# A change to a kernel

A Trainium2 kernel in raw Bass. Each change is traced through the code before it is run; then its result is given, and at the end why.

## The inputs

From the reference program:

~~~python
D_MODEL = 1024
BATCH = 1
SEQ = 1024
DEPTH = 1
DEC_BATCH = 1
DEC_SEQ = 512
PAST_LEN = 128
D_MIX = D_MODEL
HEAD_DIM = 64
CONV_W = 3 * D_MIX // 8
FOURIER_W = D_MIX // 4
SGU_W = D_MIX - CONV_W - FOURIER_W
CONV_HEADS = CONV_W // HEAD_DIM
FOURIER_GROUPS = FOURIER_W // HEAD_DIM
SGU_HEADS = SGU_W // HEAD_DIM
CONV_K = 3
CHUNK = 128
IN_W = 3 * CONV_W + FOURIER_W + 2 * SGU_W
SPLITS = (CONV_W, 2 * CONV_W, 3 * CONV_W, 3 * CONV_W + FOURIER_W, 3 * CONV_W + FOURIER_W + SGU_W)
N_EXPERTS = 16
CAPACITY_FACTOR = 2
D_EXPERT = D_MODEL
N_MOD = 6
EPS = 1e-6
kernel_name = 'hybrid_parallel_conv_fourier_sgu_ec_moe_encoder'
_drawn_inputs = setup_inputs
def setup_inputs(seed: int = 0) -> dict:
    key = jax.random.key(seed)
    ks = jax.random.split(key, 24)
    nrm = jax.random.normal
    f32 = jnp.float32
    return {
        'x_prompt': nrm(ks[0], (BATCH, SEQ, D_MODEL), f32),
        'x_sample': nrm(ks[1], (DEC_BATCH, DEC_SEQ, D_MODEL), f32),
        'c_prompt': nrm(ks[2], (BATCH, D_MODEL), f32),
        'c_sample': nrm(ks[3], (DEC_BATCH, D_MODEL), f32),
        'w_ada': nrm(ks[4], (DEPTH, D_MODEL, N_MOD * D_MODEL), f32) * (0.5 * D_MODEL ** -0.5),
        'b_ada': nrm(ks[5], (DEPTH, N_MOD * D_MODEL), f32) * 0.02,
        'g_mix': 1.0 + 0.02 * nrm(ks[6], (DEPTH, D_MODEL), f32),
        'w_in': nrm(ks[7], (DEPTH, D_MODEL, IN_W), f32) * D_MODEL ** -0.5,
        'conv_w': nrm(ks[8], (DEPTH, CONV_K, CONV_W), f32) * CONV_K ** -0.5,
        'g_sgu': 1.0 + 0.02 * nrm(ks[9], (DEPTH, SGU_W), f32),
        'w_spatial': nrm(ks[10], (DEPTH, SGU_HEADS, CHUNK, CHUNK), f32) * CHUNK ** -0.5,
        'b_spatial': 1.0 + 0.02 * nrm(ks[11], (DEPTH, SGU_HEADS, CHUNK), f32),
        'g_grp': 1.0 + 0.02 * nrm(ks[12], (DEPTH, D_MIX), f32),
        'w_out': nrm(ks[13], (DEPTH, D_MIX, D_MODEL), f32) * D_MIX ** -0.5,
        'g_ffn': 1.0 + 0.02 * nrm(ks[14], (DEPTH, D_MODEL), f32),
        'w_router': nrm(ks[15], (DEPTH, D_MODEL, N_EXPERTS), f32) * D_MODEL ** -0.5,
        'w_gate': nrm(ks[16], (DEPTH, N_EXPERTS, D_MODEL, D_EXPERT), f32) * D_MODEL ** -0.5,
        'w_up': nrm(ks[17], (DEPTH, N_EXPERTS, D_MODEL, D_EXPERT), f32) * D_MODEL ** -0.5,
        'w_down': nrm(ks[18], (DEPTH, N_EXPERTS, D_EXPERT, D_MODEL), f32) * D_EXPERT ** -0.5,
        'g_final': 1.0 + 0.02 * nrm(ks[19], (D_MODEL,), f32),
    }
def setup_inputs(seed=0):
    import zlib
    import numpy as np
    out = dict(_drawn_inputs(seed))
    spreads = {}
    factors = {'g_mix': 5.952,
     'g_sgu': 8.0,
     'b_spatial': 8.0,
     'g_grp': 8.0,
     'g_ffn': 8.0,
     'g_final': 2.829}
    for name, (base, spread) in spreads.items():
        noise = np.random.default_rng([zlib.crc32(name.encode()), seed]).standard_normal(out[name].shape)
        drawn = base * np.exp(spread * noise) if base else spread * noise
        out[name] = __import__('jax').numpy.asarray(drawn.astype(out[name].dtype))
    for name, factor in factors.items():
        out[name] = (out[name] * factor).astype(out[name].dtype)
    return out
~~~

## The kernel

This version passes the check below. Parts that the changes do not touch are left out, as marked.

~~~python
import numpy as np
import concourse.bass as bass
from concourse import mybir
P = 128
D = 1024
KB = D // P
W = (1024, 512)
BASE = (0, W[0])
TOK = sum(W)
NT = TOK // P
GT = 4
GW = GT * P
NG = tuple(w // GW for w in W)
TL = tuple(w // P for w in W)
T0 = (0, TL[0])
CONV_W, FOUR_W, SGU_W = 384, 256, 384
HD = 64
# ... lines 18 to 21 left out
NE = 16
CAP_P, CAP_S = 2 * W[0] // NE, 2 * W[1] // NE
CAP = CAP_P + CAP_S
CAPS = (CAP_P, CAP_S)
# ... lines 26 to 31 left out
SPL = 6
FB = D // P
N_EARLY = 2
FIN_GROUPS = ((0, 2), (2, 5), (5, 8), (8, 12))
F32, F32R, U32 = mybir.dt.float32, mybir.dt.float32r, mybir.dt.uint32
ACT = mybir.ActivationFunctionType
ALU = mybir.AluOpType
# ... lines 39 to 45 stand in the diff
    out, blocks, ada = [], 0, 0
    for i in range(3):
        out += [("zc", i), ("za", i), ("zb", i)]
    out += [("zv", 0), ("zv", 1), ("vt", 0), ("zv", 2), ("vt", 1), ("zf", 0), ("vt", 2), ("zf", 1), ("zu", 0),
            ("ab", 0), ("zu", 1), ("zu", 2)]
    if s:
        return out
    mixed = []
    for step in out:
        mixed.append(step)
        if step[0] in COL:
            blocks += 1
            for _ in range(0 if blocks < 3 else 2 if blocks < 17 else 4):
                mixed.append(("ada", ada))
                ada += 1
    assert ada == N_ADA * KB
    return mixed
FIRST = (("zc", 0), ("za", 0))
def weight_stream():
    out = []
    for s in range(2):
        for kind, i in z_steps(s):
# ... lines 68 to 77 left out
def bank_events():
# ... lines 79 to 86 left out
    def x_blocks(s, g, first, end):
        for b in range(first, end):
            job("hT", s, g, b)
    def router_blocks(s, t):
        for half in range(2):
# ... lines 92 to 112 left out
    for s in range(2):
        for n, (kind, i) in enumerate(z_steps(s)):
# ... lines 115 to 136 left out
            if s and n == AFF_STEP:
                for g in range(NG[0]):
                    job("aff", 0, g)
# ... lines 140 to 142 left out
        for name in ("even", "odd"):
            for fb in range(2):
                opened(name, s, fb)
            for fb in range(2):
                filled(name, s, fb)
        for t in range(TL[s]):
            if t >= 2:
# ... lines 150 to 156 stand in the diff
                    opened("out", s, t, k, h)
                for h in range(2):
                    filled("out", s, t, k, h)
            if t == 0:
                job("ssq", s)
            if t >= 2:
                job("lg", s, t - 2)
# ... lines 164 to 177 left out
    for g in range(NG[1]):
        job("aff", 1, g)
# ... lines 180 to 197 left out
    home, before, user, now_open, left = {}, {}, {}, set(), {b: -1 for b in range(8)}
# ... lines 199 to 215 left out
        half = s // 2
# ... lines 217 to 228 left out
def encoder_kernel(nc, a, y_p, y_s):
    K = 1024
    base = (nc.sbuf_base + 63) // 64 * 64
    def at(name, offset, shape, dt=F32):
        return nc.alloc_sbuf_tensor_at(name, [P] + shape, dt, offset=base + int(offset))
    def pair(name, offsets, shape, dt=F32):
        return [at(f"{name}{s}", offsets[s] * K, shape(W[s]), dt) for s in range(2)]
    hT = pair("hT", (0, 32), lambda w: [2, KB, w], F32R)
    Yhl = pair("Yhl", (0, 32), lambda w: [w // GW, KB, 2, GW], F32R)
# ... lines 238 to 244 left out
    xg = pair("xg", (128, 0), lambda w: [w // GW, GT, D])
    ht_a = [[at(f"ht_a{s}{n}", o * K, [GW]) for n, o in enumerate(offs)] for s, offs in enumerate(((160, 162), (176, 178)))]
    ht_d = [[at(f"ht_d{s}{n}", o * K, [GW]) for n, o in enumerate(offs)] for s, offs in enumerate(((164, 166), (196, 162)))]
# ... lines 248 to 252 left out
    vF = pair("vF", (150, 92), lambda w: [2, GW])
# ... lines 254 to 256 left out
    AB = pair("AB", (168, 168), lambda w: [w // P, 2, 2, P])
    SQ = [pair(f"SQ{k}_", o, lambda w: [w]) for k, o in enumerate(((160, 164), (176, 172), (168, 168)))]
    sqt = [pair(f"sqt{k}_", o, lambda w: [w]) for k, o in enumerate(((164, 166), (180, 174), (172, 170)))]
    wraw = at("wraw", 184 * K, [RS, D])
    svt = at("svt", 196 * K, [GW])
# ... lines 262 to 267 left out
    xr = at("xr", 64 * K, [2, D])
    x2 = at("x2", 72 * K, [2, D])
    h2 = at("h2", 80 * K, [GT, D])
    L = [at("L0", 160 * K, [TL[0], NE]), at("L1", 162 * K, [TL[1], NE])]
    idxu = at("idxu", 160.5 * K, [P], U32)
    lgT = at("lgT", 161 * K, [P])
    vals = at("vals", 161.5 * K, [P])
# ... lines 275 to 281 stand in the diff
    xT = at("xT", 40 * K, [KB, 2 * CAP], F32R)
    hid = at("hid", 52 * K, [FB, 2 * CAP], F32R)
    whi = at("whi", 64 * K, [SPL, KB * CW], F32R)
    wlo = at("wlo", 112 * K, [SPL, KB * CW], F32R)
    gu_l = at("gu_l", 160 * K, [2, 2, CAP])
    gu = at("gu", 163 * K, [2, 2, CAP])
    sg = at("sg", 166 * K, [2, CAP])
# ... lines 289 to 293 left out
    fin = [at(f"fin{t}", o * K, [D]) for t, o in enumerate((32, 36, 0, 4, 8, 12, 16, 20, 24, 28, 64, 68))]
# ... lines 295 to 347 left out
    home, before = bank_plan(events)
# ... lines 349 to 352 left out
    for who in ("act", "dve", "dve_sums", "dve_mod"):
        nth |= {k: n + 1 for n, k in enumerate(k for k in drains if drainer[k] == who)}
# ... lines 355 to 361 left out
    def bank(*key):
        return ps[:, home[key], :]
# ... lines 364 to 417 left out
    sel_ready, wrt_in, exp_in, exp_out, aff_ready, topk_ready, routed = sems(
# ... lines 419 to 449 left out
    with nc.Block() as block:
        @block.sync
        def _(sp):
# ... lines 453 to 568 left out
        def _(pool):
# ... lines 570 to 600 left out
            def scatter(e, copies):
# ... lines 602 to 606 left out
                pool.indirect_dma_start(acc_d, bass.IndirectOffsetOnAxis(ap=iscat[:, 0:1], axis=0), ye[:, 0, :],
                                        None, compute_op=ALU.add).then_inc(scattered, 16)
                pool.indirect_dma_start(acc_d, bass.IndirectOffsetOnAxis(ap=iscat[0:CAP_S, 1:2], axis=0),
                                        ye[0:CAP_S, 1, :], None, compute_op=ALU.add).then_inc(scattered, 16)
# ... lines 611 to 639 left out
            pool.indirect_dma_start(accg[0:CAP_S, 1, :], None, acc_d,
                                    bass.IndirectOffsetOnAxis(ap=iscat[0:CAP_S, 1:2], axis=0)).then_inc(accg_in, 16)
# ... lines 642 to 646 left out
            pool.indirect_dma_start(y_s[0], bass.IndirectOffsetOnAxis(ap=rowy[0:CAP_S, 0:1], axis=0),
                                    ye[0:CAP_S, 1, :], None).then_inc(rows_out, 16)
        @block.scalar
        def _(act):
            n_step, n_split = [0], [0]
            def step(ins):
                ins.then_inc(act_step, 1)
                n_step[0] += 1
            def after_step():
                act.wait_ge(act_step, n_step[0])
            def drain(ins, *key):
                assert drainer[key] == "act"
                ins.then_inc(drained["act"], 1)
# ... lines 660 to 672 left out
            def split_ahead(chunks):
                last = ring_n[chunks[-1]] + SR - 1
                end = len(ring) if ring_n[chunks[0]] >= first_s else first_s
# ... lines 676 to 701 left out
            def hT_drains(s, g, pairs):
                act.wait_ge(gsm_ready, 2 if pairs.stop <= 2 else 4)
                cols = slice(GW * g, GW * (g + 1))
                for i in pairs:
# ... lines 706 to 713 left out
                    drain(act.activation(hT[s][:, 0, 2 * i, cols], tmp, ACT.Copy), "hT", s, g, 2 * i)
                    act.wait_ge(ht_mod, n + 1)
                    act.activation(hT[s][:, 0, 2 * i + 1, cols], ht_d[s][n % 2][:, :], ACT.Copy).then_inc(hT_hi, 1)
            def mixers(s):
# ... lines 718 to 721 left out
                for n, (kind, i) in enumerate(z_steps(s)):
# ... lines 723 to 729 left out
                    for g in range(NG[s]):
                        cols = slice(GW * g, GW * (g + 1))
                        if kind == "zc":
# ... lines 733 to 735 left out
                            drain(act.activation(zc_sb[s][:, cols], bank("zc", s, i, g), ACT.Copy), "zc", s, i, g)
                        if kind == "zf":
                            wait_filled(act, "zf", s, i, g)
                            drain(act.activation(zfT[s][:, i, cols], bank("zf", s, i, g), ACT.Copy), "zf", s, i, g)
                        if kind == "zu":
# ... lines 741 to 744 left out
                            drain(act.activation(Y[s][:, 5 + i, cols], bank("zu", s, i, g), ACT.Gelu_apprx_tanh),
                                  "zu", s, i, g)
                        if kind == "zv":
# ... lines 748 to 751 left out
                            drain(act.activation(vF[s][:, m % 2, :], bank("zv", s, i, g), ACT.Gelu_apprx_tanh),
# ... lines 753 to 755 left out
                    if kind == "ab":
# ... lines 757 to 759 left out
                        for t in range(1, TL[s], 2):
                            wait_filled(act, "ab", s, t)
                            drain(act.activation(AB[s][:, t, :, :, :].rearrange("p a b c -> p (a b c)"),
# ... lines 763 to 773 left out
            def mixers_end(s):
# ... lines 775 to 792 left out
                for fb in range(2):
                    wait_filled(act, "even", s, fb)
                    drain(act.activation(Y[s][:, 3 + fb, half:2 * half], bank("even", s, fb)[:, 0:half], ACT.Copy),
# ... lines 796 to 806 left out
            def h2T_drain(s, t):
                wait_filled(act, "h2T", s, t, 0)
                wait_h2t_free(act, s, t)
                drain(act.activation(h2T[:, 0:GT, :].rearrange("p b n -> p (b n)"), bank("h2T", s, t, 0), ACT.Copy),
                      "h2T", s, t, 0)
            def lg_drain(s, t):
                wait_filled(act, "lg", s, t)
                wait_lgt_free(act, s, t)
                drain(act.activation(lgT[:, :], bank("lg", s, t)[:, 0:P], ACT.Copy), "lg", s, t)
            def residual(s):
                for t in range(TL[s]):
# ... lines 818 to 820 left out
                    for h in range(2):
# ... lines 822 to 824 left out
                        drain(act.activation(x2[:, tt % 2, GW * h:GW * (h + 1)], bank("out", s, t, 0, h), ACT.Copy,
# ... lines 826 to 890 left out
            def final_rsqrt(n):
                first, end = FIN_GROUPS[n]
                act.wait_ge(var_f, n + 1)
                act.activation(rsf[:, first:end], rsf[:, first:end], ACT.Sqrt).then_inc(std_f, 1)
# ... lines 895 to 942 left out
        def _(pe):
# ... lines 944 to 950 left out
            def fill(ins, *key):
                assert events[order[0]] == ("fill", key), (key, events[order[0]])
                order[0] += 1
                ins.then_inc(bank_filled, 1)
            def mm(out, lhsT, rhs, start, stop):
                return pe.matmul(out, lhsT, rhs, start=start, stop=stop, skip_group_check=True)
            def ada_mix(half):
                open_bank("adam", half)
                for k in range(KB):
                    pe.wait_ge(ada_in[KB * half + k], 16)
                    for j in range(4):
                        ins = mm(ada_bank("adam", half)[32 * j:32 * (j + 1), :], silw[:, k, :],
# ... lines 963 to 971 left out
            def ada(c):
# ... lines 973 to 977 left out
                for j in range(4):
                    ins = mm(ada_bank("ada", n)[32 * j:32 * (j + 1), :], silw[:, k, :],
# ... lines 980 to 982 left out
                    if k < KB - 1:
                        ins.then_inc(ada_used, 1)
# ... lines 985 to 997 left out
            def z_first(s, g, i):
# ... lines 999 to 1002 left out
                for k in (2 * i, 2 * i + 1):
                    for kind, b in FIRST:
# ... lines 1005 to 1007 left out
                        for w, h in ((0, 0), (0, 1), (1, 0)):
                            ins = mm(bank(kind, s, b, g), slot_of(c)[:, w, P * k:P * (k + 1)],
# ... lines 1010 to 1012 left out
            def w_in_block(s, kind, i):
# ... lines 1014 to 1016 left out
                for k in range(KB):
                    cols = slice(P * k, P * (k + 1))
                    for w, h in ((0, 0), (0, 1), (1, 0)):
                        for g in range(NG[s]):
                            last = k == KB - 1 and w == 1
                            ins = mm(out[g], slot_of(c)[:, w, cols], hT[s][:, h, k, GW * g:GW * (g + 1)],
# ... lines 1023 to 1025 left out
            def mixers(s):
                for i in range(KB // 2):
                    wait_pair(s, NG[s] - 1, i)
                for n, (kind, i) in enumerate(z_steps(s)):
# ... lines 1030 to 1042 left out
                    else:
                        wait_drained(pe, "zf", s, 1, NG[s] - 1)
                        for t in range(TL[s]):
                            half = TL[s] // 2
                            first = 2 * P * (t % half) + t // half
                            out = open_bank("ab", s, t)
                            for fb in range(2):
                                ins = pe.matmul(out[:, 2 * P * fb:2 * P * (fb + 1)],
# ... lines 1051 to 1061 left out
            def gating(s):
                pe.wait_ge(v_ready, T0[s] + TL[s])
                wait_drained(pe, "wsp", 1)
                for i in range(3):
                    for g in range(NG[s]):
                        out = open_bank("sv", s, i, g)
                        for t in range(GT):
                            for q in range(2):
                                h = 2 * i + q
                                ins = pe.matmul(out[HD * q:HD * (q + 1), P * t:P * (t + 1)],
# ... lines 1072 to 1074 left out
            def sequence_dft(s):
# ... lines 1076 to 1078 left out
                for par, name in enumerate(("even", "odd")):
                    out = [open_bank(name, s, fb) for fb in range(2)]
                    for m in range(tiles * par, tiles * (par + 1)):
# ... lines 1082 to 1084 left out
                        for fb in range(2):
                            for ab in range(2):
                                ins = mm(out[fb][:, 0:half], AB[s][:, m, fb, ab, :],
# ... lines 1088 to 1091 left out
                        if not last:
                            ins.then_inc(dft_used, 1)
            def w_out_tile(s, t):
                tile = slice(P * (t % GT), P * (t % GT + 1))
                for k in NORMS:
# ... lines 1097 to 1102 left out
                    for b in blocks:
                        for y, w in ((0, 0), (0, 1), (1, 0)):
                            for h in range(2):
                                last = b == blocks[-1] and y == 1
                                ins = mm(out[h], Yhl[s][:, t // GT, b, y, tile], wo[:, b, w, GW * h:GW * (h + 1)],
# ... lines 1108 to 1118 left out
            def router_logits(s, t):
                out = open_bank("lg", s, t)
                pe.wait_ge(wrt_in, 16)
                for half in range(2):
                    wait_drained(pe, "h2T", s, t, half)
                    for j in range(GT):
                        ins = mm(out[32 * j:32 * (j + 1), 0:P], silw[:, GT * half + j, :], h2T[:, GT * half + j, :],
# ... lines 1126 to 1139 left out
            def index_columns(s):
                pe.wait_ge(topk_ready, s + 1)
                out = open_bank("idx", s)
                cap = CAPS[s]
                pe.transpose(out[0:cap, 0:NE], vals[0:NE, 0:cap], ident[0:NE, 0:NE])
                fill(pe.transpose(out[:, NE:2 * NE], idxf[0:NE, 0:P], ident[0:NE, 0:NE]), "idx", s)
# ... lines 1146 to 1150 left out
            for n, heads in enumerate((range(4), range(4, N_SGU))):
                out = open_bank("wsp", n)
                for i, h in enumerate(heads):
# ... lines 1154 to 1174 left out
            z_first(0, 1, 3)
            for s in range(2):
                mixers(s)
                gating(s)
                sequence_dft(s)
                for t in range(TL[s]):
                    if t >= 2:
# ... lines 1182 to 1188 stand in the diff
                        pe.wait_ge(sq_added, 5 * (s + 1))
                        pe.wait_ge(ones_set, 1)
                        out = open_bank("ssq", s)
                        for n in range(3 * TL[s]):
                            ins = pe.matmul(out[:, n:n + 1], SQ[n % 3][s][:, P * (n // 3):P * (n // 3 + 1)], ones[:, :],
                                            start=True, stop=True)
                        fill(ins, "ssq", s)
# ... lines 1196 to 1212 left out
            def tokens(e):
                pe.wait_ge(xe_in, e * 32 + 32)
                for k in range(4):
                    for i in range(2):
                        cols = slice(P * (k + 4 * i), P * (k + 4 * i + 1))
                        pe.transpose(ps[:, k, CAP * i:CAP * i + CAP_P], xe[:, 0, cols], ident[:, :])
                    both = ps[:, k, 0:2 * CAP].rearrange("p (a n) -> p a n", a=2)[:, :, CAP_P:CAP]
                    pe.transpose(both, xe[:, 1, P * k:P * (k + 1)], ident[:, :]).then_inc(t_filled, 1)
            def product(out, slot, f):
                for k in range(KB):
                    w = slice(CW * k + P * (f % 2), CW * k + P * (f % 2) + P)
# ... lines 1224 to 1277 left out
        def _(dve):
            n_step, n_split = [0], [0]
            def step(ins):
                ins.then_inc(dve_step, 1)
                n_step[0] += 1
            def after_step():
                dve.wait_ge(dve_step, n_step[0])
            def drain(ins, *key):
                ins.then_inc(drained[drainer[key]], 1)
            def split_lo(c):
                dve.wait_ge(ws_hi, split_n[c] + 1)
                pair_of = wo[:, c[1], :, :] if c[0] == "wo" else slot_of(c)
                dve.tensor_tensor(pair_of[:, 1, :], wraw[:, raw_n[c] % RS, :], pair_of[:, 0, :].bitcast(F32),
                                  ALU.subtract).then_inc(ws_lo, 1)
            def split_ahead(chunks):
                last = ring_n[chunks[-1]] + SR - 1
                end = len(ring) if ring_n[chunks[0]] >= first_s else first_s
# ... lines 1295 to 1299 left out
            for j in (2, 3):
                after_step()
                ins = dve.tensor_tensor(sel[:, :], sel[:, :], ident[:, 32 * j:32 * j + NE], ALU.add)
                step(ins) if j < 3 else ins.then_inc(sel_ready, 1)
            wait_filled(dve, "vec")
            drain(dve.tensor_copy(VT[:, :], bank("vec")[:, 0:V_N]), "vec")
            def ada_drain(n):
# ... lines 1307 to 1310 left out
                drain(dve.tensor_tensor(cols, ada_bank("ada", n), brow_r[:, n, :], ALU.add), "ada", n)
            def x_norm(s, g):
# ... lines 1313 to 1315 left out
                dve.tensor_scalar(r, ssx[:, tt:tt + GT], 1.0 / D, EPS, ALU.mult, ALU.add).then_inc(var_x, 1)
# ... lines 1317 to 1319 left out
                for t in range(GT):
                    x = xg[s][:, g, t, :]
                    dve.tensor_scalar(x, x, rsx[:, tt + t:tt + t + 1], None, ALU.mult).then_inc(xn_ready, 1)
            def hT_drains(s, g, pairs):
                cols = slice(GW * g, GW * (g + 1))
                for i in pairs:
# ... lines 1326 to 1328 left out
                    dve.tensor_scalar(tmp, bank("hT", s, g, b), scale_of(s, b), shift_of(s, b),
                                      ALU.mult, ALU.add).then_inc(ht_mod, 1)
                    wait_drained(dve, "hT", s, g, b - 1)
                    dve.tensor_tensor(hT[s][:, 1, b - 1, cols], ht_a[s][n % 2][:, :],
                                      hT[s][:, 0, b - 1, cols].bitcast(F32), ALU.subtract).then_inc(hT_lo, 1)
                    dve.wait_ge(hT_hi, n + 1)
                    drain(dve.tensor_tensor(hT[s][:, 1, b, cols], tmp, hT[s][:, 0, b, cols].bitcast(F32),
# ... lines 1336 to 1344 left out
            def ab_and_v(s):
# ... lines 1346 to 1353 left out
                dve.tensor_scalar(r, r, 1.0 / SGU_W, EPS, ALU.mult, ALU.add).then_inc(var_v, 1)
                for t in range(0, TL[s], 2):
                    wait_filled(dve, "ab", s, t)
                    drain(dve.tensor_copy(AB[s][:, t, :, :, :].rearrange("p a b c -> p (a b c)"), bank("ab", s, t)),
# ... lines 1358 to 1361 left out
                for t in range(TL[s]):
                    dve.tensor_scalar(v[s][:, t, :], v[s][:, t, :], r[:, t:t + 1], None, ALU.mult).then_inc(v_ready, 1)
            def mixers(s, between):
# ... lines 1365 to 1371 left out
                for n, (kind, i) in enumerate(z_steps(s)):
# ... lines 1373 to 1377 left out
                    for g in range(NG[s]):
                        cols = slice(GW * g, GW * (g + 1))
                        if kind == "za":
                            wait_filled(dve, "za", s, i, g)
                            wait_drained(dve, "zc", s, i, g)
                            drain(dve.tensor_tensor(a_pad[s][:, 1 + GW * g:1 + GW * (g + 1)], bank("za", s, i, g),
                                                    zc_sb[s][:, cols], ALU.mult), "za", s, i, g)
                        if kind == "zb":
                            wait_filled(dve, "zb", s, i, g)
                            drain(dve.tensor_tensor(Y[s][:, i, cols], bank("zb", s, i, g), cv[s][:, cols], ALU.mult),
                                  "zb", s, i, g)
                        if kind == "vt":
                            wait_filled(dve, "vt", s, i, g)
                            drain(dve.tensor_copy(v[s][:, GT * g:GT * (g + 1), P * i:P * (i + 1)],
# ... lines 1392 to 1401 left out
            def gating(s):
                dve.wait_ge(bsp_in, 16 * N_SGU)
                wait_drained(dve, "ada", N_ADA - 1)
                for i in range(3):
                    for g in range(NG[s]):
                        cols = slice(GW * g, GW * (g + 1))
# ... lines 1408 to 1410 left out
                        step(dve.scalar_tensor_tensor(
                            out=svt[:, :].rearrange("p (a n) -> p a n", a=GT),
                            in0=bank("sv", s, i, g).rearrange("p (a n) -> p a n", a=GT),
                            scalar=VT[:, V_GSGU + i:V_GSGU + i + 1],
                            in1=bsp[:, i:i + 1, :].to_broadcast([P, GT, P]), op0=ALU.mult, op1=ALU.add))
                        after_step()
                        wait_drained(dve, "zu", s, i, g)
                        drain(dve.tensor_tensor(Y[s][:, 5 + i, cols], Y[s][:, 5 + i, cols], svt[:, :], ALU.mult),
                              "sv", s, i, g)
            n_y = [0]
            def y_split_lo(s, blocks):
                for b in blocks:
                    n_y[0] += 1
                    dve.wait_ge(y_hi, n_y[0])
                    dve.scalar_tensor_tensor(out=Yhl[s][:, :, b, 1, :],
                                             in0=Y[s][:, b, :].rearrange("p (g n) -> p g n", n=GW),
                                             scalar=VT[:, V_GGRP + b:V_GGRP + b + 1],
                                             in1=Yhl[s][:, :, b, 0, :].bitcast(F32), op0=ALU.mult, op1=ALU.subtract
                                             ).then_inc(y_lo, 1)
            def mixers_end(s):
                half = W[s] // 2
# ... lines 1432 to 1434 left out
                def add_square(n):
# ... lines 1436 to 1439 left out
                    dve.tensor_tensor(SQ[k][s][:, :], SQ[k][s][:, :], sqt[k][s][:, :], ALU.add).then_inc(sq_added, 1)
                w_out_lo(0)
                gating(s)
                w_out_lo(1)
                y_split_lo(s, range(3))
                w_out_lo(2)
                y_split_lo(s, range(5, KB))
                w_out_lo(3, 4)
# ... lines 1448 to 1453 stand in the diff
                    wait_filled(dve, "odd", s, fb)
                    wait_drained(dve, "even", s, fb)
                    o, e = bank("odd", s, fb)[:, 0:half], Y[s][:, 3 + fb, half:2 * half]
                    step(dve.tensor_tensor(Y[s][:, 3 + fb, 0:half], o, e, ALU.add))
                    after_step()
                    drain(dve.tensor_tensor(e, e, o, ALU.subtract), "odd", s, fb)
# ... lines 1460 to 1462 left out
                tiles = slice(T0[s], T0[s] + TL[s])
                drain(dve.tensor_copy(ssy[:, tiles, :].rearrange("p t k -> p (t k)"), bank("ssq", s)[:, 0:3 * TL[s]]),
                      "ssq", s)
                wait_drained(dve, "ssq", s)
                for k, width in enumerate((CONV_W, FOUR_W, SGU_W)):
                    dve.tensor_scalar(rsy[:, tiles, k:k + 1], ssy[:, tiles, k:k + 1], 1.0 / width, EPS, ALU.mult,
                                      ALU.add).then_inc(var_y, 1)
# ... lines 1470 to 1472 left out
            def h2T_drain(s, t):
                wait_filled(dve, "h2T", s, t, 1)
                wait_h2t_free(dve, s, t)
                drain(dve.tensor_copy(h2T[:, GT:KB, :].rearrange("p b n -> p (b n)"), bank("h2T", s, t, 1)),
                      "h2T", s, t, 1)
            def lt_drain(s, t):
                wait_filled(dve, "lt", s, t)
                drain(dve.tensor_copy(L[s][:, t, :], bank("lt", s, t)[:, 0:NE]), "lt", s, t)
            def residual(s):
                dve.wait_ge(ffn_in, 48 * (s + 1))
                dve.scalar_tensor_tensor(out=gsf_b[:, :], in0=gsf_b[:, :], scalar=1.0, in1=gffn_b[:, :],
                                         op0=ALU.add, op1=ALU.mult).then_inc(gsf_ready, 1)
                dve.wait_ge(gsf_ready, s + 1)
                dve.wait_ge(gtm_in, 16 * (s + 1))
                for t in range(TL[s]):
                    tt = T0[s] + t
                    if t >= 2:
# ... lines 1490 to 1496 stand in the diff
                            o = x2[:, tt % 2, GW * h:GW * (h + 1)]
                            wait_filled(dve, "out", s, t, k, h)
                            wait_drained(dve, "out", s, t, before, h)
                            drain(dve.scalar_tensor_tensor(out=o, in0=bank("out", s, t, k, h),
                                                           scalar=rsy[:, tt, k:k + 1], in1=o, op0=ALU.mult,
                                                           op1=ALU.add), "out", s, t, k, h)
# ... lines 1503 to 1508 left out
                    step(dve.tensor_tensor(o, o, gtm_b[:, :], ALU.mult))
                    dve.wait_ge(xr_in[tt % 2], 16 * (tt // 2 + 1))
                    after_step()
                    dve.tensor_tensor(o, o, xr[:, tt % 2, :], ALU.add).then_inc(x2_ready, 1)
# ... lines 1513 to 1517 left out
                    dve.tensor_scalar(r, ss2[:, tt:tt + 1], 1.0 / D, EPS, ALU.mult, ALU.add).then_inc(var_2, 1)
                    dve.wait_ge(std_2, tt + 1)
                    step(dve.reciprocal(r, r))
                    after_step()
                    hh = h2[:, tt % GT, :]
                    step(dve.scalar_tensor_tensor(out=hh, in0=x2[:, tt % 2, :], scalar=r, in1=gsf_b[:, :],
                                                  op0=ALU.mult, op1=ALU.mult))
                    after_step()
                    dve.tensor_tensor(hh, hh, shf_b[:, :], ALU.add).then_inc(h2_ready, 1)
                    if s == 0 and t == GT + 1:
                        x_norm(1, 0)
                    if s == 0 and t == GT + 2:
# ... lines 1530 to 1539 stand in the diff
                    lt_drain(1, TL[1] - 1)
            def softmax(s):
                n = TL[s]
                wait_drained(dve, "lt", s, n - 1)
                step(dve.tensor_reduce(smax[:, 0:n, 0], L[s][:, 0:n, :], AX.X, ALU.max))
                after_step()
                dve.tensor_tensor(L2[:, 0:n, :], L[s][:, 0:n, :], smax[:, 0:n, :].to_broadcast([P, n, NE]), ALU.subtract
                                  ).then_inc(exp_in, 1)
                dve.wait_ge(exp_out, s + 1)
                step(dve.tensor_reduce(smax[:, 0:n, 0], L2[:, 0:n, :], AX.X, ALU.add))
                after_step()
                step(dve.reciprocal(smax[:, 0:n, :], smax[:, 0:n, :]))
                after_step()
# ... lines 1553 to 1575 stand in the diff
                if s:
                    step(dve.memset(halfrow[0:CAP_S, :], float(2 * BASE[s])))
                    step(dve.memset(halfrow[CAP_S:P, :], float(2 * BASE[s] + 1)))
                    step(dve.memset(gates[cap:P, s, :], 0.0))
                    step(dve.memset(rowid[cap:P, s, :], 0))
                    after_step()
                dve.tensor_copy(gates[0:cap, s, :], bank("idx", s)[0:cap, 0:NE]).then_inc(routed, 1)
                dve.tensor_scalar(rowid[0:cap, s, :], bank("idx", s)[0:cap, NE:2 * NE], float(BASE[s]), None, ALU.add
                                  ).then_inc(routed, 1)
                if s:
                    dve.tensor_scalar(rowg[:, 1, :], bank("idx", 1)[:, NE:2 * NE], 2.0, halfrow[:, 0:1], ALU.mult, ALU.add
                                      ).then_inc(routed, 1)
                else:
                    dve.tensor_copy(rowg[:, 0, :], bank("idx", 0)[:, NE:2 * NE]).then_inc(routed, 1)
                if s:
                    dve.tensor_copy(rowy[0:cap, :], bank("idx", 1)[0:cap, 2 * NE - 1:2 * NE]).then_inc(routed, 1)
                dve.wait_ge(routed, 7 if s else 3)
                drain(dve.memset(tick[:, 0:1], 0.0), "idx", s)
                wait_drained(dve, "idx", s)
            def mod_drain(half):
                dve.wait_ge(brow_in, 16 * 6)
                wait_filled(dve, "adam", half)
                drain(dve.tensor_tensor(stage_m[:, half, :], ada_bank("adam", half), brow_m[:, half, :], ALU.add),
                      "adam", half)
                wait_filled(dve, "mod", half)
                drain(dve.tensor_copy(modT[:, half, :, :, :], ada_bank("mod", half).rearrange(
                    "p (m j n) -> p m j n", m=2, j=4)[:, :, :, 0:2]), "mod", half)
                wait_drained(dve, "mod", half)
                for s in range(2):
                    gmix = VT[:, V_GMIX + 4 * half:V_GMIX + 4 * half + 4].rearrange("p (c m) -> p m c", c=2)
                    dve.scalar_tensor_tensor(out=gsm[:, s, half, :, :], in0=modT[:, half, :, 2:4, s], scalar=1.0,
                                             in1=gmix, op0=ALU.add, op1=ALU.mult).then_inc(gsm_ready, 1)
# ... lines 1608 to 1610 left out
            for n, (h0, h1) in enumerate(((0, 4), (4, N_SGU))):
                wait_filled(dve, "wsp", n)
                drain(dve.tensor_copy(wspT[:, h0:h1, :].rearrange("p a n -> p (a n)"),
                                      bank("wsp", n)[:, 0:P * (h1 - h0)]), "wsp", n)
            for _ in FIRST:
# ... lines 1616 to 1627 left out
            def routing_of_prompt(n):
                if n in (1, 3, 5):
                    lt_drain(0, 5 + n // 2)
                if n in (1, 3):
                    h2T_drain(0, 6 + n // 2)
                if n == SOFTMAX_STEP:
                    softmax(0)
# ... lines 1635 to 1643 stand in the diff
            aff_drains(1)
            for n in range(CAP_S // 8):
                topk_eight(1, n)
            topk_end(1)
            chosen(1)
            def split(e, j):
                dve.wait_ge(w_hi, e * N_CH + (j + 1))
                dve.tensor_tensor(wlo[:, j % SPL, :], raw[:, j % RAW, :], whi[:, j % SPL, :].bitcast(F32), ALU.subtract
                                  ).then_inc(w_split, 1)
            def tokens_lo(e):
                for k in range(4):
                    dve.wait_ge(t_hi, e * 4 + (k + 1))
                    dve.tensor_tensor(xT[:, k:k + 5:4, CAP:2 * CAP],
                                      ps[:, k, 0:2 * CAP].rearrange("p (a n) -> p a n", a=2),
                                      xT[:, k:k + 5:4, 0:CAP].bitcast(F32), ALU.subtract).then_inc(t_lo, 1)
            def hidden_lo(e, f):
                dve.wait_ge(hid_hi, e * FB + (f + 1))
                for dst, src in ((CAP, slice(CAP_P, CAP)), (CAP + CAP_S, slice(0, CAP_P))):
                    n = src.stop - src.start
                    dve.tensor_tensor(hid[:, f, dst:dst + n], hidf[:, f % 2, src], hid[:, f, src].bitcast(F32), ALU.subtract
                                      ).then_inc(hid_lo, 1)
            def outputs(e):
# ... lines 1666 to 1670 left out
                for n in range(2):
                    cols = slice(GW * n, GW * (n + 1))
                    dve.scalar_tensor_tensor(out=ye[:, 0, cols], in0=ps[:, 4 + n, :], scalar=gcur[:, 0:1],
                                             in1=gtf_b[:, 0, cols], op0=ALU.mult, op1=ALU.mult).then_inc(ye_ready, 1)
                dve.wait_ge(ysl_copied, e + 1)
                y = ye[0:CAP_S, 1, :]
                dve.tensor_tensor(y.rearrange("p (a n) -> p a n", a=2), ps[0:CAP_S, 6:8, :],
                                  ysl[0:CAP_S, :].rearrange("p (a n) -> p a n", a=2), ALU.add).then_inc(ye_sum, 1)
                dve.wait_ge(ye_sum, e + 2)
                dve.scalar_tensor_tensor(out=y, in0=y, scalar=gcur[0:CAP_S, 1:2], in1=gtf_b[0:CAP_S, 1, :],
                                         op0=ALU.mult, op1=ALU.mult).then_inc(ye_ready, 1)
            def expert(e, last=False):
                for f in range(FB):
                    b = 2 * (f % 2)
                    dve.wait_ge(lo_copied, e * FB + (f + 1))
                    dve.tensor_tensor(gu[:, f % 2, :, :], ps[:, b:b + 2, 0:CAP], gu_l[:, f % 2, :, :], ALU.add).then_inc(gu_summed, 1)
# ... lines 1687 to 1690 left out
                    dve.tensor_tensor(hidf[:, f % 2, :], sg[:, f % 2, :], gu[:, f % 2, 1, :], ALU.mult).then_inc(hid_done, 1)
# ... lines 1692 to 1699 left out
            def final_var(n):
                first, end = FIN_GROUPS[n]
                dve.wait_ge(ssf_ready, end)
# ... lines 1703 to 1705 left out
                dve.reciprocal(rsf[:, first:end], rsf[:, first:end]).then_inc(rsf_ready, 1)
            def final_scale(t):
                n = [t < end for _, end in FIN_GROUPS].index(True)
                dve.wait_ge(rsf_ready, n + 1)
                dve.scalar_tensor_tensor(out=fin[t][:, :], in0=fin[t][:, :], scalar=rsf[:, t:t + 1], in1=gfin_b[:, :],
                                         op0=ALU.mult, op1=ALU.mult).then_inc(fin_ready, 1)
            def rows_final(n):
                y, r = ye[0:CAPS[n], n, :], ssr[0:CAPS[n], n:n + 1]
                dve.wait_ge(ssr_ready, n + 1)
                dve.tensor_scalar(r, r, 1.0 / D, EPS, ALU.mult, ALU.add).then_inc(var_r, 1)
# ... lines 1716 to 1720 left out
            def last_outputs():
# ... lines 1722 to 1731 left out
                for n in range(2):
                    cols = slice(GW * n, GW * (n + 1))
                    dve.scalar_tensor_tensor(out=ye[:, 0, cols], in0=ps[:, 4 + n, :], scalar=gcur[:, 0:1],
                                             in1=gtf_b[:, 0, cols], op0=ALU.mult, op1=ALU.mult).then_inc(ye_ready, 1)
                dve.wait_ge(ye_ready, e * 3 + 2)
                dve.wait_ge(accg_in, 32)
                dve.tensor_tensor(ye[:, 0, :], ye[:, 0, :], accg[:, 0, :], ALU.add).then_inc(rows_sum, 1)
                dve.wait_ge(ysl_copied, NE)
                y = ye[0:CAP_S, 1, :]
                dve.tensor_tensor(y.rearrange("p (a n) -> p a n", a=2), ps[0:CAP_S, 6:8, :],
                                  ysl[0:CAP_S, :].rearrange("p (a n) -> p a n", a=2), ALU.add).then_inc(ye_sum, 1)
                dve.wait_ge(ye_sum, NE + 1)
                dve.scalar_tensor_tensor(out=y, in0=y, scalar=gcur[0:CAP_S, 1:2], in1=gtf_b[0:CAP_S, 1, :],
                                         op0=ALU.mult, op1=ALU.mult).then_inc(ye_ready, 1)
                dve.wait_ge(ye_ready, e * 3 + 3)
                dve.tensor_tensor(y, y, accg[0:CAP_S, 1, :], ALU.add).then_inc(rows_sum, 1)
# ... lines 1748 to 1774 left out
~~~

## The check

Each version is built for the chip and then run in the instruction-level simulator with its race detector on. The run must end, and the outputs must be finite and agree with the reference within bounds. A version can fail by a data race, a semaphore race, a deadlock, NaN or inf, wrong values, a read of memory that it has not written, or a refusal by the build. The simulator fills memory that was never written with NaN and refuses most reads of bytes that still belong to an earlier tile.

## Change 1, to the kernel above

~~~diff
--- before.py
+++ after.py
@@ -39,7 +39,8 @@
 AX = mybir.AxisListType
 V_C, V_GMIX, V_GGRP, V_CONV, V_GSGU, V_N = 0, 16, 24, 32, 41, 44
 SOFTMAX_STEP, AFF_STEP = 5, 6
-ROUNDS_LATE = 2
+IDX_TILE = 1
+HALF_AT = 32
 NORMS = (0, 2, 1)
 BLOCKS = (range(0, 3), range(3, 5), range(5, 8))
 def z_steps(s):
@@ -150,7 +151,7 @@
                 router_blocks(s, t - 2)
             if t >= 3:
                 job("lt", s, t - 3)
-            if s and t == TL[1] - 1:
+            if s and t == IDX_TILE:
                 job("idx", 0)
             for k in NORMS:
                 for h in range(2):
@@ -275,7 +276,8 @@
     idxf = at("idxf", 162.5 * K, [P])
     L2 = at("L2", 163 * K, [TL[0], NE])
     affm = at("affm", 163.5 * K, [TL[0], NE])
-    aff = at("aff", 176 * K, [W[0]])
+    aff = at("aff", 176 * K, [W[0] // 2])
+    merge_v, merge_i, merge_m = (at(f"merge_{n}", (178 + i / 2) * K, [P]) for i, n in enumerate("vim"))
     wsp6 = at("wsp6", 172 * K, [N_SGU, P])
     raw = at("raw", 0, [RAW, KB * CW])
     xe = at("xe", 32 * K, [2, D])
@@ -1182,7 +1184,7 @@
                         router_blocks(s, t - 2)
                     if t >= 3:
                         router_tokens(s, t - 3)
-                    if s and t == TL[1] - 1:
+                    if s and t == IDX_TILE:
                         index_columns(0)
                     w_out_tile(s, t)
                     if t == 0:
@@ -1448,6 +1450,8 @@
                 add_square(0)
                 add_square(1)
                 w_out_lo(5, 6, 7)
+                if s:
+                    topk_end(0)
                 add_square(2)
                 add_square(3)
                 for fb in range(2):
@@ -1490,7 +1494,7 @@
                         h2T_drain(s, t - 2)
                     if t >= 3:
                         lt_drain(s, t - 3)
-                    if s and t == TL[1] - 1:
+                    if s and t == IDX_TILE:
                         chosen(0)
                     for k, before in ((2, 0), (1, 2)):
                         for h in range(2):
@@ -1530,10 +1534,6 @@
                         for _ in range(2):
                             split_lo(ring[n_split[0]])
                             n_split[0] += 1
-                    if s and t < ROUNDS_LATE:
-                        topk_eight(0, CAP_P // 8 - ROUNDS_LATE + t)
-                    if s and t == ROUNDS_LATE:
-                        topk_end(0)
                 if s:
                     lt_drain(1, TL[1] - 2)
                     h2T_drain(1, TL[1] - 1)
@@ -1553,23 +1553,46 @@
                 dve.tensor_tensor(affm[:, 0:n, :], L2[:, 0:n, :], smax[:, 0:n, :].to_broadcast([P, n, NE]), ALU.mult
                                   ).then_inc(aff_ready, 1)
             def aff_drains(s):
+                half = W[s] // 2
                 for g in range(NG[s]):
                     wait_filled(dve, "aff", s, g)
-                    drain(dve.tensor_copy(aff[0:NE, GW * g:GW * (g + 1)], bank("aff", s, g)[0:NE, :]), "aff", s, g)
+                    for q in range(2):
+                        first, end = max(GW * g, half * q), min(GW * (g + 1), half * (q + 1))
+                        if first < end:
+                            ins = dve.tensor_copy(aff[HALF_AT * q:HALF_AT * q + NE, first - half * q:end - half * q],
+                                                  bank("aff", s, g)[0:NE, first - GW * g:end - GW * g])
+                            if end < GW * (g + 1):
+                                step(ins)
+                    drain(ins, "aff", s, g)
                 wait_drained(dve, "aff", s, NG[s] - 1)
             def topk_eight(s, n):
-                eight, row = slice(8 * n, 8 * n + 8), aff[0:NE, 0:W[s]]
+                eight, row = slice(8 * n, 8 * n + 8), aff[0:HALF_AT + NE, 0:W[s] // 2]
                 after_step()
-                step(dve.max(vals[0:NE, eight], row))
+                step(dve.max(vals[0:HALF_AT + NE, eight], row))
                 after_step()
-                step(dve.max_index(idxu[0:NE, eight], vals[0:NE, eight], row))
-                step(dve.match_replace(row, vals[0:NE, eight], row, -2.0))
+                step(dve.max_index(idxu[0:HALF_AT + NE, eight], vals[0:HALF_AT + NE, eight], row))
+                step(dve.match_replace(row, vals[0:HALF_AT + NE, eight], row, -2.0))
             def topk_end(s):
+                cap = CAPS[s]
+                first, second = slice(0, NE), slice(HALF_AT, HALF_AT + NE)
+                v0, i0, other, where = vals[first, 0:cap], idxf[first, 0:cap], merge_v[first, 0:cap], merge_i[first, 0:cap]
                 after_step()
+                step(dve.tensor_copy(other, vals[second, 0:cap][:, ::-1]))
+                step(dve.tensor_scalar(where, idxu[second, 0:cap][:, ::-1], float(W[s] // 2), None, ALU.add))
+                step(dve.tensor_copy(i0, idxu[first, 0:cap]))
+                after_step()
+                step(dve.tensor_tensor(merge_m[first, 0:cap], v0, other, ALU.is_ge))
+                step(dve.tensor_tensor(i0, i0, where, ALU.subtract))
+                after_step()
+                step(dve.tensor_tensor(v0, v0, other, ALU.max))
+                step(dve.tensor_tensor(i0, i0, merge_m[first, 0:cap], ALU.mult))
+                after_step()
+                ins = dve.tensor_tensor(i0, i0, where, ALU.add)
                 if s:
-                    step(dve.tensor_copy(idxf[0:NE, CAP_S:2 * CAP_S], idxu[0:NE, 0:CAP_S]))
+                    step(ins)
                     after_step()
-                dve.tensor_copy(idxf[0:NE, 0:CAPS[s]], idxu[0:NE, 0:CAPS[s]]).then_inc(topk_ready, 1)
+                    ins = dve.tensor_copy(idxf[0:NE, CAP_S:2 * CAP_S], idxf[0:NE, 0:CAP_S])
+                ins.then_inc(topk_ready, 1)
             def chosen(s):
                 cap = CAPS[s]
                 wait_filled(dve, "idx", s)
@@ -1635,9 +1658,12 @@
                 if n == AFF_STEP:
                     aff_drains(0)
                 if AFF_STEP < n:
-                    topk_eight(0, n - AFF_STEP - 1)
-            assert len(z_steps(1)) == AFF_STEP + 1 + CAP_P // 8 - ROUNDS_LATE
+                    for _ in range(2 if n in (AFF_STEP + 1, AFF_STEP + 2) else 1):
+                        topk_eight(0, n_round[0])
+                        n_round[0] += 1
+            n_round = [0]
             mixers(1, routing_of_prompt)
+            assert n_round[0] == CAP_P // 8
             mixers_end(1)
             residual(1)
             softmax(1)
~~~

### Trace

1. The diff, hunk by hunk.
- Constants: `ROUNDS_LATE` goes, `IDX_TILE = 1` and `HALF_AT = 32` arrive.
- `bank_events`: `job("idx", 0)` moves from sample tile 3 to tile 1; this feeds `bank_plan`.
- SBUF: `aff` shrinks to `[W[0] // 2]`; `merge_v`, `merge_i`, `merge_m` are new at 178, 178.5 and 179 K.
- PE: `index_columns(0)` moves to `t == 1`; waits on `topk_ready`, bank `("idx", 0)`.
- DVE `mixers_end`: `topk_end(0)` is inserted for `s = 1`.
- DVE `residual`: `chosen(0)` moves to `t == 1`; the late `topk_eight` and `topk_end(0)` calls go.
- `aff_drains`: halves go to partitions 0:16 and 32:48 of `aff`.
- `topk_eight`: works on partitions `0:HALF_AT + NE` of `aff`, `vals`, `idxu`.
- `topk_end`: a merge of the two halves through the `merge_*` tensors.
- `routing_of_prompt`: sixteen rounds inside `mixers(1, ...)`, counted by `n_round`.

2. Round count. `z_steps(1)` has 9 + 12 = 21 steps, which agrees with the old assert: 6 + 1 + 16 - 2 = 21. Steps 7 to 20 are 14 calls; steps 7 and 8 run two rounds each, giving 2 + 2 + 12 = 16 = `CAP_P // 8` with `CAP_P = 128`. The new assert holds. `n_round` is bound before `mixers(1, routing_of_prompt)` runs the closure.

3. Space. `aff` holds 512 fp32 = 2048 bytes, 176 to 178 K. The three merge tensors hold 128 fp32 = 512 bytes each, 178 to 179.5 K. The old `aff` covered 176 to 180 K, so nothing grows.

4. Writes into `aff` for `s = 0`, with `half = 512` and `NG[0] = 2`.
- g = 0, q = 0: `first, end` = 0, 512; writes `aff[0:16, 0:512]` from bank columns 0:512. `end < 512` is false, so no `step`.
- g = 0, q = 1: first 512, end 512; skipped. `drain` goes on the q = 0 copy.
- g = 1, q = 0: first 512, end 512; skipped.
- g = 1, q = 1: first 512, end 1024; writes `aff[32:48, 0:512]` and carries the drain.
Each bank still gets one drain, and `wait_drained(dve, "aff", s, NG[s] - 1)` stands before the first read.

5. Writes for `s = 1`, with `half = 256` and one group. q = 0 writes `aff[0:16, 0:256]` from columns 0:256, and `256 < 512` makes it a `step`. q = 1 writes `aff[32:48, 0:256]` from columns 256:512 and carries the drain. The first copy is covered by `after_step()` at the head of `topk_eight`, the second by `wait_drained`. The destination starts at partition 32, a quadrant start, with a single PSUM input and a 4-byte dtype.

6. The read. `row = aff[0:HALF_AT + NE, 0:W[s] // 2]` is partitions 0 to 47, and `dve.max(vals[0:HALF_AT + NE, eight], row)` reads all 48. Who writes partitions 16 to 31 of `aff`? Steps 4 and 5 list every write of `aff_drains`: partitions 0:16 and 32:48 only, since the slice is `HALF_AT * q:HALF_AT * q + NE` with `NE = 16`. The diff adds no memset of `aff`. The old code read only `aff[0:NE, ...]`, so it had no use for those partitions. The only other write to `aff` is `match_replace(row, ...)`, which comes after the `max` and itself reads `row`. So at step n = 7 of `mixers(1, ...)`, in `topk_eight(0, 0)`, the `max` reads 16 partitions by 512 columns that no instruction has written under the name `aff`.

7. What those bytes hold. Offset 176 K is shared: `ht_a[1][0]` sits at 176 K with `[GW]` fp32 = 2048 bytes, exactly the extent of the new `aff`, on all 128 partitions. `SQ[1][0]` sits at 176 K with 1024 fp32, 176 to 180 K. `SQ[1][0]` is summed in `add_square` during `mixers_end(0)` and read by the PE as `SQ[n % 3][s][:, P * (n // 3):...]`; both precede `mixers(1, ...)`. `ht_a[1][0]` is the scratch of the sample's `hT_drains`, whose output the sample's first matmuls need; the writing lines are left out. Whichever of the two wrote last, partitions 16 to 31 belong to an earlier tensor when the `max` reads them, and the simulator refuses most reads of bytes that still belong to an earlier tile. This occurs on every schedule.

8. Would the values matter without that refusal? The Trainium skill, page "VectorE: DVE Perf Modes", states that each partition lane is an independent pipeline. `topk_end` reads only `first = 0:16` and `second = 32:48`, so lanes 16 to 31 never reach an output. The defect is the read itself, not a wrong result.

9. Waits inside `topk_eight`. `after_step()` stands before `max` and before `max_index`; `max_index` and `match_replace` both read `vals`, covered by that second wait. `match_replace` overwrites `row` directly after `max_index` reads it, on the same queue; the diff keeps this pair's order. Two rounds back to back are separated by the opening `after_step()`.

10. `topk_end`. `other`, `where` and `i0` are written, then `after_step()`, then read by `is_ge` and `subtract`. `merge_m` is written before the next `after_step()` and read after it; `v0` is overwritten by `max` only after that wait. All two-input instructions start both inputs at partition 0. The copies from `second` have one input each. `merge_*` rows 0:16, columns 0:cap are written before they are read. Whether the builder takes `[:, ::-1]` is not decided by the printed lines; a step of -1 is an access the engine has.

11. The merge arithmetic. Each half is sorted descending with cap entries; the larger of `v0[j]` and the other half's entry `cap - 1 - j` yields the top cap of the union. The index is `(i0 - where) * m + where`, which is `i0` for m = 1 and `where` for m = 0, below 1024 and exact in fp32. For `s = 1` the last copy fills `idxf[0:16, 64:128]` after `after_step()`, so the PE's read of `idxf[0:NE, 0:P]` is covered by `topk_ready`.

12. The moved `idx` job. `topk_ready` reaches 1 in `mixers_end(1)`, before the PE's wait at `t == 1`, and `topk_end(0)` waits only on `dve_step`. The events, the PE and the DVE all place the job just before the `out` banks of tile 1, so the assert in `fill` agrees. The removed calls in `residual` carried only `after_step()` waits. Do `merge_v` and `merge_i` at 178 to 179 K collide with `ht_a[1][1]` or `SQ[1][0]`? Both are finished before `mixers_end(1)`: the sample's mixers have consumed `hT`, and the sample's squares sit at 164, 172 and 168 K, with `sqt` at 166, 174 and 170 K.

13. Weighing. The counts, the bank order and the merge close on printed lines. A build refusal of the reversed slice is possible but not shown by any printed line. The read of step 6 is certain and comes at the first `dve.max` of `topk_eight(0, 0)`, before `topk_end` runs. The run is expected to stop there on a read of `aff[16:32]`, which still holds another tensor's data.

Verdict before the run: it reads memory that it has not written, or goes out of bounds (chance of passing: 10 in 100).

### Result

The version read memory that it had not written, or went out of bounds.

~~~text
RuntimeError: Attempt to read data for sbuf tensor aff_122 (id: 79) accessed memory that's potentially conflicting with
  - ht_a10_66 (line 234, 
~~~

## Trying a fix

Step 6 found this fault: the `max` reads rows 16:32 of `aff_122`, still owned by `ht_a10_66`, the scratch named in step 7. The message is cut after it. A repair must write those rows; `aff_drains`, behind its first bank wait, serves both sequences.

~~~diff
--- before.py
+++ after.py
@@ -1557,4 +1557,7 @@
                 for g in range(NG[s]):
                     wait_filled(dve, "aff", s, g)
+                    if g == 0:
+                        step(dve.memset(aff[0:HALF_AT, 0:half], 0.0))
+                        after_step()
                     for q in range(2):
                         first, end = max(GW * g, half * q), min(GW * (g + 1), half * (q + 1))
~~~

The memset gives `aff` all of rows 0:32, and `after_step()` orders it before the copy over rows 0:16. It starts at partition 0, behind the wait that already guarded writes there. Rows 16:32 hold equal zeros, which no output reads. Remaining risks are the reversed slices, and the merge tensors at 178 to 179.5 K in `topk_end(1)`, where left-out tensors may lie. The patch itself adds little risk. Chance of passing: 77 in 100.

The patched version passed the check.

The pass confirms that the zeroed rows end the refusal; it was not run on a chip. The patch only quiets the check: rows 16:32 reach no output. It costs a memset and a wait per sequence; for `s = 1` columns 0:256 were already written. "A repair must write those rows" is too strong: separate calls on 0:16 and 32:48 would also do. "Equal zeros" holds until `match_replace` writes -2.0.

## Why change 1 failed

The rule comes from the message and the check: most reads of bytes that still belong to another tensor are refused, this `max`'s among them, whether or not the values reach an output. Before the change `aff` also lay over `ht_a[1][0]` at 176 K, and reached on to 180 K, but the rounds read only `aff[0:NE, 0:W[s]]`, all of it written by the copies.

Likely only the checker objects: the Trainium skill, page "VectorE: DVE Perf Modes", states that the partition lanes are independent pipelines, and `topk_end` takes only `first` and `second`.

The trace in hindsight. Step 6 decided it. Step 7 left the last owner open between `ht_a[1][0]` and `SQ[1][0]` because the writing lines are left out; the message names `ht_a10_66`, which is `ht_a[1][0]`, and is cut before it could name any other. The doubt of steps 10 and 13 about `[:, ::-1]` is settled for the build and the simulator, since the patched version keeps `topk_end` unchanged. Step 12 rested partly on left-out lines for the claim that `ht_a[1][1]` and `SQ[1][0]` are finished before the `merge_*` writes; the patched version keeps that placement and passes. The trace named no second fault, and none showed.

To carry over. When a change widens an instruction's partition range to cover two separated row groups in one pass, list who writes the partitions in the gap under the tensor's own name before the first read, above all where the tensor shares its offset with an earlier one.
